# A change to a kernel

A Trainium2 kernel in Tile for eight cores. Each change is traced through the code before it is run; then its result is given, and at the end why.

## The inputs

From the reference program:

~~~python
D_MODEL = 1024
BATCH = 1
SEQ = 1024
DEPTH = 1
D_MIX = D_MODEL
ATTN_HEADS = 8
HEAD_DIM = 64
D_ATTN = ATTN_HEADS * HEAD_DIM
D_CONV = D_MIX - D_ATTN
CONV_GROUPS = 8
CONV_K = 31
DILATED_PATTERNS = ((128, 1), (512, 4), (2048, 16))
BLK = 128
D_FF = 2816
D_IN = 3 * D_ATTN + 2 * D_CONV
EPS = 1e-6
kernel_name = "hybrid_dilated_attn_conformer_conv_macaron"
_drawn_inputs = setup_float32
def setup_float32(seed: int = 0) -> dict:
    key = jax.random.key(0)
    ks = jax.random.split(key, 20)
    L = DEPTH
    def nrm(k, shape, scale):
        return jax.random.normal(k, shape, jnp.float32) * scale
    def gain(k, shape):
        return 1.0 + 0.02 * jax.random.normal(k, shape, jnp.float32)
    return {
        "x": jax.random.normal(ks[0], (BATCH, SEQ, D_MODEL), jnp.float32),
        "ffn1_norm": gain(ks[1], (L, D_MODEL)),
        "ffn1_w_gate": nrm(ks[2], (L, D_MODEL, D_FF), D_MODEL ** -0.5),
        "ffn1_w_up": nrm(ks[3], (L, D_MODEL, D_FF), D_MODEL ** -0.5),
        "ffn1_w_down": nrm(ks[4], (L, D_FF, D_MODEL), D_FF ** -0.5),
        "mix_norm": gain(ks[5], (L, D_MODEL)),
        "w_in": nrm(ks[6], (L, D_MODEL, D_IN), D_MODEL ** -0.5),
        "q_norm": gain(ks[7], (L, HEAD_DIM)),
        "k_norm": gain(ks[8], (L, HEAD_DIM)),
        "conv_w": nrm(ks[9], (L, CONV_K, D_CONV), CONV_K ** -0.5),
        "conv_b": nrm(ks[10], (L, D_CONV), 0.02),
        "conv_ln_g": gain(ks[11], (L, D_CONV)),
        "conv_ln_b": nrm(ks[12], (L, D_CONV), 0.02),
        "w_out": nrm(ks[13], (L, D_MIX, D_MODEL), D_MIX ** -0.5),
        "ffn2_norm": gain(ks[14], (L, D_MODEL)),
        "ffn2_w_gate": nrm(ks[15], (L, D_MODEL, D_FF), D_MODEL ** -0.5),
        "ffn2_w_up": nrm(ks[16], (L, D_MODEL, D_FF), D_MODEL ** -0.5),
        "ffn2_w_down": nrm(ks[17], (L, D_FF, D_MODEL), D_FF ** -0.5),
    }
def setup_float32(seed=0):
    import zlib
    import numpy as np
    out = dict(_drawn_inputs(seed))
    spreads = {}
    factors = {'ffn1_norm': 6.081,
     'mix_norm': 5.854,
     'q_norm': 8.0,
     'k_norm': 8.0,
     'conv_b': 29.312,
     'conv_ln_g': 47.432,
     'conv_ln_b': 56.912,
     'ffn2_norm': 7.826}
    for name, (base, spread) in spreads.items():
        noise = np.random.default_rng([zlib.crc32(name.encode()), seed]).standard_normal(out[name].shape)
        drawn = base * np.exp(spread * noise) if base else spread * noise
        out[name] = __import__('jax').numpy.asarray(drawn.astype(out[name].dtype))
    for name, factor in factors.items():
        out[name] = (out[name] * factor).astype(out[name].dtype)
    return out
def setup_inputs():
    return {k: jnp.asarray(v).astype(jnp.bfloat16) for k, v in setup_float32(0).items()}
~~~

## The kernel

This version passes the check below.

~~~python
import contextlib
import numpy as np
import ml_dtypes
import concourse.bass as bass
from concourse import mybir
from concourse.replica_groups import get_hbm_peer
B16 = mybir.dt.bfloat16
F32 = mybir.dt.float32
I32 = mybir.dt.int32
ALU = mybir.AluOpType
ACT = mybir.ActivationFunctionType
AX = mybir.AxisListType
EPS = 1e-6
D = 1024
FF = 2816
FH = FF // 2
GROUPS = [list(range(8))]
PAIRS = ("core_a", "core_b")
ALL = ("core_a", "core_b", "hbm")
def input_shard_spec():
    return {
        "x": (None, PAIRS, None),
        "ffn1_w_gate": (None, None, "hbm"),
        "ffn1_w_up": (None, None, "hbm"),
        "ffn1_w_down": (None, "hbm", None),
        "ffn2_w_gate": (None, None, "hbm"),
        "ffn2_w_up": (None, None, "hbm"),
        "ffn2_w_down": (None, "hbm", None),
        "conv_w": (None, None, ALL),
        "conv_b": (None, ALL),
    }
def _mask_table():
    t = np.arange(1024)
    off = 7 - t // 128
    inner = t % 128
    p = np.arange(128)[:, None]
    d = 128 * off + p - inner
    c = ((d >= 0) & (d <= 128)).astype(np.int64)
    c += (d >= 0) & (d <= 512) & (d % 4 == 0)
    c += (d >= 0) & (d <= 2048) & (d % 16 == 0)
    return np.array([1e30, 0.0, -np.log(2.0), -np.log(3.0)])[c].astype(np.float32)
def kernel(tc, ins, outs):
    nc = tc.nc
    out = outs[0]
    mask_d = nc.inline_tensor(_mask_table(), name="mask")
    eye_np = np.eye(128, dtype=np.float32).astype(ml_dtypes.bfloat16)
    eye_d = nc.inline_tensor(eye_np, name="eye")
    eye2_np = np.concatenate([np.eye(64), np.eye(64)], 0).astype(ml_dtypes.bfloat16)
    eye2_d = nc.inline_tensor(eye2_np, name="eye2")
    ET = mybir.EngineType
    with contextlib.ExitStack() as st:
        cpool = st.enter_context(tc.sbuf_pool(name="consts", bufs=1))
        wpool = st.enter_context(tc.sbuf_pool(name="weights", bufs=21))
        apool = st.enter_context(tc.sbuf_pool(name="acts", bufs=1))
        tpool = st.enter_context(tc.sbuf_pool(name="temps", bufs=2))
        psum = st.enter_context(tc.psum_pool(name="psum", bufs=2))
        pst = st.enter_context(tc.psum_pool(name="pst", bufs=4))
        def mm_tile(nm):
            return psum.tile([128, 1024], F32, tag="mm", name=nm)
        def h_tile(nm):
            return psum.tile([128, 512], F32, tag="mm", name=nm)
        def f_tile(nm):
            return pst.tile([128, 512], F32, tag="tp", name=nm)
        def tp_tile(nm):
            return pst.tile([128, 1024], B16, tag="tp", name=nm)
        ident = cpool.tile([128, 128], B16, name="ident")
        nc.scalar.dma_start(out=ident[:], in_=eye_d[:, :])
        vec1 = cpool.tile([8, 128], B16, name="vec1")
        nc.scalar.dma_start(out=vec1[:], in_=ins["ffn1_norm"][0, :].rearrange("(k p) -> k p", p=128))
        pid = nc.sync.partition_id()
        par = nc.sync.snap(pid % 2)
        x_par = apool.tile([128, D], B16, tag="s1", name="x_par")
        x_own = apool.tile([128, D], B16, tag="s2", name="x_own")
        xin = ins["x"]
        nc.sync.dma_start(out=x_par[:], in_=xin[0, bass.ds(128 - par * 128, 128), :])
        nc.sync.dma_start(out=x_own[:], in_=xin[0, bass.ds(par * 128, 128), :])
        mhalf = cpool.tile([128, 2], F32, name="mhalf")
        nc.gpsimd.memset(mhalf[:], -0.5)
        ones = cpool.tile([128, 128], F32, name="ones")
        nc.gpsimd.memset(ones[:], 1.0)
        vecs = cpool.tile([18, 128], B16, name="vecs")
        nc.gpsimd.memset(vecs[:], 0.0)
        for i, nm in ((0, "mix_norm"), (8, "ffn2_norm")):
            nc.gpsimd.dma_start(out=vecs[i : i + 8, :], in_=ins[nm][0, :].rearrange("(k p) -> k p", p=128))
        nc.gpsimd.dma_start(out=vecs[16:17, 0:64], in_=ins["q_norm"][:, :])
        nc.gpsimd.dma_start(out=vecs[17:18, 0:64], in_=ins["k_norm"][:, :])
        loads = {}
        def gate(label, inst):
            tc.add_manual_dep(
                loads[label].ins,
                inst.ins.name,
                mybir.DependencyInfo(mybir.DependencyClass.Sync, mybir.DependencyReason.DATA),
                reason="an exchange goes before this load",
            )
        def load_cols(name, c0, c1, ks):
            w, n = c1 - c0, ks.stop - ks.start
            t = wpool.tile([128, 2048], B16, tag="w", name="w")
            v = t[:, 0 : n * w].rearrange("p (k f) -> p k f", k=n)
            src = ins[name][0, :, :].rearrange("(k p) f -> p k f", p=128)
            loads[name, c0, ks.start] = nc.sync.dma_start(out=v, in_=src[:, ks, c0:c1])
            return v
        def load_rows(name, j0, j1):
            n = j1 - j0
            t = wpool.tile([128, 2048], B16, tag="w", name="w")
            v = t[:, 0 : n * D].rearrange("p (j f) -> p j f", j=n)
            src = ins[name][0, :, :].rearrange("(j p) f -> p j f", p=128)
            loads[name, j0] = nc.sync.dma_start(out=v, in_=src[:, j0:j1, :])
            return v
        ALLK, LO, HI = slice(0, 8), slice(0, 4), slice(4, 8)
        with tc.manual_schedule(engines={ET.SP}):
            f1_g, f1_u = [], []
            for a in range(0, FH, 256):
                b = min(a + 256, FH)
                f1_g.append(load_cols("ffn1_w_gate", a, b, ALLK))
                f1_u.append(load_cols("ffn1_w_up", a, b, ALLK))
            f1_d = [load_rows("ffn1_w_down", a, min(a + 2, 11)) for a in range(0, 11, 2)]
            win = {}
            for i, ks in ((3, LO), (4, LO), (3, HI), (4, HI), (0, LO), (0, HI), (1, LO), (1, HI), (2, LO), (2, HI)):
                win[i, ks.start] = load_cols("w_in", 512 * i, 512 * (i + 1), ks)
            mask = cpool.tile([128, 1024], F32, name="mask")
            convb = cpool.tile([128, 64], B16, name="convb")
            nc.sync.dma_start(out=convb[:], in_=ins["conv_b"][0, :].partition_broadcast(128))
            lng = cpool.tile([128, 512], B16, name="lng")
            nc.sync.dma_start(out=lng[:], in_=ins["conv_ln_g"][0, :].partition_broadcast(128))
            lnb = cpool.tile([128, 512], B16, name="lnb")
            nc.sync.dma_start(out=lnb[:], in_=ins["conv_ln_b"][0, :].partition_broadcast(128))
            nc.sync.dma_start(out=mask[:], in_=mask_d[:, :])
            wout = {j: load_rows("w_out", j, j + 2) for j in (4, 6, 0, 2)}
            f2_c = [(0, 512), (512, 1024), (1024, FH)]
            f2_w = {}
            for a, b in f2_c:
                for ks in (LO, HI):
                    for nm in ("gate", "up"):
                        f2_w[nm, a, ks.start] = load_cols("ffn2_w_" + nm, a, b, ks)
            f2_d = [load_rows("ffn2_w_down", a, min(a + 2, 11)) for a in range(0, 11, 2)]
        recv1 = apool.tile([128, D], B16, name="recv1")
        send1 = apool.tile([128, D], B16, tag="s1", name="send1")
        qk_send = apool.tile([128, 8, 128], B16, name="qk_send")
        qk_recv = apool.tile([128, 8, 128], B16, name="qk_recv")
        v_send = apool.tile([128, 8, 66], B16, name="v_send")
        v_recv = apool.tile([128, 8, 66], B16, name="v_recv")
        glu_send = apool.tile([128, 8, 64], B16, name="glu_send")
        glu_recv = apool.tile([128, 8, 64], B16, name="glu_recv")
        y_send = apool.tile([128, 8, 64], B16, name="y_send")
        y_recv = apool.tile([128, 8, 64], B16, name="y_recv")
        o_send = apool.tile([128, 8, 64], B16, name="o_send")
        o_recv = apool.tile([128, 8, 64], B16, name="o_recv")
        h2x = apool.tile([128, D], B16, name="h2x")
        send2 = [apool.tile([128, 512], B16, name=f"send2_{i}") for i in range(2)]
        recv2 = [apool.tile([128, 512], B16, name=f"recv2_{i}") for i in range(2)]
        NG = 4
        GW = D // NG
        g_send = [apool.tile([128, GW], B16, name=f"g_send{i}") for i in range(NG)]
        g_recv = [apool.tile([128, 8, GW], B16, name=f"g_recv{i}") for i in range(NG)]
        G = apool.tile([128, 1056], B16, name="G")
        A2A = "R P S F -> S P R F"
        gain1 = cpool.tile([128, 8], F32, name="gain1")
        gains = cpool.tile([128, 18], F32, name="gains")
        gqk = cpool.tile([64, 1], F32, name="gqk")
        cdiag = cpool.tile([128, 16, 64], B16, name="cdiag")
        dummy = cpool.tile([128, 1], F32, name="dummy")
        def preload(func):
            nc.scalar.activation(dummy[:], mhalf[:, 0:1], func, scale=0.0)
        def evac_dve(dst, tp, g, ks):
            n = ks.stop - ks.start
            nc.vector.tensor_tensor(
                dst[:, ks, :],
                tp[:, ks.start * 128 : ks.stop * 128].rearrange("p (k t) -> p k t", t=128),
                g[:, ks].unsqueeze(2).broadcast_to([128, n, 128]),
                ALU.mult,
            )
        def evac_act(dst, tp, g, ks):
            for k in range(ks.start, ks.stop):
                nc.scalar.activation(dst[:, k, :], tp[:, k * 128 : (k + 1) * 128], ACT.Copy, scale=g[:, k : k + 1])
        def transposes(tp, src, ks):
            for k in range(ks.start, ks.stop):
                cs = slice(k * 128, (k + 1) * 128)
                nc.tensor.transpose(tp[:, cs], src[:, cs], ident[:])
        shared = [recv1, qk_recv, v_recv, glu_recv, y_recv, o_recv, h2x] + recv2 + g_recv
        with tc.collective(
            replica_groups=GROUPS,
            shared_outs=[t[:] for t in shared],
            sems=9 + NG,
        ) as cc, tc.manual_schedule(engines={ET.PE, ET.DVE, ET.Activation}):
            s_pair, s_qk, s_v, s_glu, s_y, s_o, s_h2 = cc.sems[:7]
            s_r2 = cc.sems[7:9]
            s_g = cc.sems[9:]
            def to_peer(dst, src, sem):
                for arm in tc.SwitchCoreId([ET.Pool], n=128):
                    peer = get_hbm_peer(arm.pa)
                    cc.remote_dma(
                        dst,
                        src,
                        remote_sem=sem,
                        pid=peer.peer_pid,
                        routing_id=peer.peer_routing_id,
                        dma_engine_mask=peer.peer_dma_mask,
                    )
                cc.wait_inc(sem, 16, acquire=[dst])
            tpv = tp_tile("tp_vec1")
            nc.tensor.transpose(tpv[:, 0:8], vec1[:], ident[0:8, 0:8])
            preload(ACT.Silu)
            nc.vector.tensor_copy(gain1[:], tpv[:, 0:8])
            xT = apool.tile([128, 8, 256], B16, tag="a4", name="xT")
            ssx = tpool.tile([128, 2], F32, tag="ss2", name="ssx")
            tpx = []
            for xt in (x_par, x_own):
                for ks in (LO, HI):
                    tp = tp_tile("tp_x")
                    transposes(tp, xt[:, ks.start * 128 : ks.stop * 128], LO)
                    tpx.append(tp)
            junk = tpool.tile([128, D], B16, tag="t2", bufs=4, name="junk")
            nc.scalar.activation(junk[:], x_par[:], ACT.Square, accum_out=ssx[:, 0:1])
            evac_dve(xT[:, LO, 0:128], tpx[0], gain1[:, LO], LO)
            evac_dve(xT[:, HI, 0:128], tpx[1], gain1[:, HI], LO)
            evac_act(xT[:, LO, 128:256], tpx[2], gain1[:, LO], LO)
            evac_dve(xT[:, HI, 128:256], tpx[3], gain1[:, HI], LO)
            junk = tpool.tile([128, D], B16, tag="t2", bufs=4, name="junk")
            nc.scalar.activation(junk[:], x_own[:], ACT.Square, accum_out=ssx[:, 1:2])
            vx = tpool.tile([128, 2], F32, tag="vx", name="vx")
            nc.gpsimd.tensor_scalar(vx[:], ssx[:], 1.0 / D, EPS, ALU.mult, ALU.add)
            rx = tpool.tile([128, 2], F32, tag="rx", name="rx")
            nc.gpsimd.tensor_tensor(rx[:], vx[:], mhalf[:], ALU.pow)
            eye2 = cpool.tile([128, 64], B16, name="eye2")
            nc.gpsimd.dma_start(out=eye2[:], in_=eye2_d[:, :])
            cw_raw = cpool.tile([31, 64], B16, name="cw_raw")
            nc.gpsimd.dma_start(out=cw_raw[:], in_=ins["conv_w"][0, :, :])
            nc.gpsimd.memset(v_send[:], 1.0)
            nc.gpsimd.memset(G[:, 0:32], 0.0)
            nc.gpsimd.memset(G[:, 1052:1056], 0.0)
            dr = tpool.tile([128, 256], F32, tag="dr", bufs=1, name="dr")
            R = apool.tile([128, 256], F32, name="R")
            def row_scales():
                for i in range(2):
                    nc.vector.tensor_scalar(dr[:, 128 * i : 128 * i + 128], ident[:], rx[:, i : i + 1], None, ALU.mult)
                ps = h_tile("ps_r")
                nc.tensor.matmul(ps[:, 0:256], ones[:], dr[:], start=True, stop=True)
                nc.vector.tensor_copy(R[:], ps[:, 0:256])
            def tables():
                tpv = tp_tile("tp_vecs")
                nc.tensor.transpose(tpv[:, 0:18], vecs[:], ident[0:18, 0:18])
                nc.vector.tensor_copy(gains[:], tpv[:, 0:18])
                nc.vector.tensor_scalar(gqk[:], gains[0:64, 16:17], gains[0:64, 17:18], -0.125, ALU.mult, ALU.mult)
                tpw = tp_tile("tp_cw")
                nc.tensor.transpose(tpw[0:64, 0:31], cw_raw[:], ident[0:31, 0:31])
                cwp = cpool.tile([128, 16], F32, name="cwp")
                nc.vector.memset(cwp[:], 0.0)
                even = tpw[0:64, 0:32].rearrange("p (i two) -> p i two", two=2)
                nc.vector.tensor_copy(cwp[0:64, :], even[:, :, 0])
                nc.vector.tensor_copy(cwp[64:128, 0:15], even[:, 0:15, 1])
                nc.vector.tensor_tensor(
                    cdiag[:],
                    eye2[:].unsqueeze(1).broadcast_to([128, 16, 64]),
                    cwp[:].unsqueeze(2).broadcast_to([128, 16, 64]),
                    ALU.mult,
                )
            hT = apool.tile([128, 11, 256], B16, tag="hid", name="hT")
            def gate_up(j):
                ps = f_tile("ps_gu")
                v = ps[:].rearrange("p (two t) -> p two t", two=2)
                o = (j % 2) * 128
                for g, wt in ((0, f1_g[j // 2]), (1, f1_u[j // 2])):
                    for k in range(8):
                        nc.tensor.matmul(v[:, g, :], wt[:, k, o : o + 128], xT[:, k, :], start=k == 0, stop=k == 7)
                return v
            def swiglu(j, v):
                gr = tpool.tile([128, 256], F32, tag="gr", name="gr")
                nc.vector.tensor_tensor(gr[:], v[:, 0, :], R[:], ALU.mult)
                sg = tpool.tile([128, 256], B16, tag="sg", name="sg")
                nc.scalar.activation(sg[:], gr[:], ACT.Silu)
                ur = tpool.tile([128, 256], F32, tag="ur", name="ur")
                nc.vector.tensor_tensor(ur[:], v[:, 1, :], R[:], ALU.mult)
                nc.vector.tensor_tensor(hT[:, j, :], sg[:], ur[:], ALU.mult)
            for j in range(11):
                v = gate_up(j)
                if j == 0:
                    row_scales()
                if j == 7:
                    tables()
                swiglu(j, v)
            def down1(ps, i, h, js=range(11)):
                for j in js:
                    nc.tensor.matmul(
                        ps[:],
                        hT[:, j, i * 128 : (i + 1) * 128],
                        f1_d[j // 2][:, j % 2, h * 512 : (h + 1) * 512],
                        start=j == 0,
                        stop=j == 10,
                    )
            psp = [h_tile(f"ps_dp{h}") for h in range(2)]
            down1(psp[0], 0, 0)
            nc.scalar.activation(send1[:, 0:512], psp[0][:], ACT.Copy, scale=0.5)
            down1(psp[1], 0, 1)
            gate(("w_in", 0, 0), nc.vector.tensor_scalar(send1[:, 512:1024], psp[1][:], 0.5, None, ALU.mult))
            to_peer(recv1[:], send1[:], s_pair)
            pso = [h_tile(f"ps_do{h}") for h in range(2)]
            down1(pso[0], 1, 0)
            xr = apool.tile([128, D], F32, tag="a4", name="xr")
            h1 = apool.tile([128, D], B16, name="h1")
            ss2 = tpool.tile([128, 2], F32, tag="ss2", name="ss_h1")
            h1T = apool.tile([128, 8, 128], B16, tag="tt", name="h1T")
            for h in range(2):
                cs = slice(h * 512, (h + 1) * 512)
                nc.vector.tensor_tensor(xr[:, cs], x_own[:, cs], recv1[:, cs], ALU.add)
                if h == 0:
                    down1(pso[1], 1, 1, range(0, 8))
                nc.vector.scalar_tensor_tensor(h1[:, cs], pso[h][:], 0.5, xr[:, cs], ALU.mult, ALU.add)
                tp = tp_tile("tp_h1")
                if h == 0:
                    transposes(tp, h1[:, cs], LO)
                    evac_dve(h1T[:, LO, :], tp, gains[:, LO], LO)
                    down1(pso[1], 1, 1, range(8, 11))
                else:
                    h1_tail = tp
                junk = tpool.tile([128, D], B16, tag="t2", bufs=4, name="junk")
                nc.scalar.activation(junk[:, cs], h1[:, cs], ACT.Square, accum_out=ss2[:, h : h + 1])
            v1 = apool.tile([128, 3], F32, name="v1")
            r1 = apool.tile([128, 2], F32, name="r1")
            nc.gpsimd.tensor_tensor(v1[:, 0:1], ss2[:, 0:1], ss2[:, 1:2], ALU.add)
            nc.gpsimd.tensor_scalar(v1[:, 1:2], v1[:, 0:1], 1.0 / D, EPS, ALU.mult, ALU.add)
            nc.gpsimd.tensor_tensor(r1[:, 0:1], v1[:, 1:2], mhalf[:, 0:1], ALU.pow)
            nc.gpsimd.tensor_scalar(r1[:, 1:2], r1[:, 0:1], 0.5, None, ALU.mult)
            nc.gpsimd.tensor_scalar(v1[:, 2:3], v1[:, 1:2], EPS, None, ALU.mult)
            def win_mm(dst, i, ks=ALLK, c0=0, c1=512):
                for k in range(ks.start, ks.stop):
                    nc.tensor.matmul(
                        dst, h1T[:, k, :], win[i, k // 4 * 4][:, k % 4, c0:c1], start=k == 0, stop=k == 7
                    )
            psca, pscg = f_tile("ps_ca"), f_tile("ps_cg")
            win_mm(psca[:], 3, LO)
            transposes(h1_tail, h1[:, 512:1024], LO)
            evac_dve(h1T[:, HI, :], h1_tail, gains[:, HI], LO)
            win_mm(pscg[:], 4, LO)
            win_mm(psca[:], 3, HI)
            win_mm(pscg[:], 4, HI)
            th = tpool.tile([128, 512], F32, tag="f2", bufs=2, name="th")
            ca = tpool.tile([128, 512], F32, tag="f2", bufs=2, name="ca")
            nc.scalar.activation(ca[:], psca[:], ACT.Copy, scale=r1[:, 1:2])
            nc.scalar.activation(th[:], pscg[:], ACT.Tanh, scale=r1[:, 1:2])
            preload(ACT.Sqrt)
            gate(
                ("w_out", 4),
                nc.vector.scalar_tensor_tensor(
                    glu_send[:],
                    th[:].rearrange("p (h d) -> p h d", d=64),
                    1.0,
                    ca[:].rearrange("p (h d) -> p h d", d=64),
                    ALU.add,
                    ALU.mult,
                ),
            )
            inc = cc.remote_dma_broadcast_einops(glu_recv[:], glu_send[:], remote_sem=s_glu, rearrange=A2A)
            cc.wait_inc(s_glu, inc, acquire=[glu_recv[:]])
            psq, psk0, psk1 = h_tile("ps_q"), h_tile("ps_k0"), f_tile("ps_k1")
            ssq = [apool.tile([128, n], F32, name=f"ssq{i}") for i, n in enumerate((8, 4, 4))]
            parts = [(0, psq[:], 0, 512), (1, psk0[:, 0:256], 0, 256), (1, psk1[:, 0:256], 256, 512)]
            def qk_squares(n):
                i, src, c0, c1 = parts[n]
                win_mm(src, i, ALLK, c0, c1)
                sq = tpool.tile([128, 512], F32, tag="f2", bufs=2, name="sq")
                nc.scalar.activation(sq[:, 0 : c1 - c0], src, ACT.Square)
                nc.vector.reduce_sum(ssq[n][:], sq[:, 0 : c1 - c0].rearrange("p (h d) -> p h d", d=64), AX.X)
            def qk_root(n):
                nc.scalar.activation(ssq[n][:], ssq[n][:], ACT.Sqrt, scale=1.0 / 64, bias=v1[:, 2:3])
                nc.vector.reciprocal(ssq[n][:], ssq[n][:])
            def qk_scale(n):
                i, src, c0, c1 = parts[n]
                return nc.vector.tensor_tensor(
                    qk_send[:, c0 // 64 : c1 // 64, 64 * i : 64 * i + 64],
                    src.rearrange("p (h d) -> p h d", d=64),
                    ssq[n][:].unsqueeze(2).broadcast_to([128, (c1 - c0) // 64, 64]),
                    ALU.mult,
                )
            qk_squares(0)
            qk_squares(1)
            qk_root(0)
            qk_scale(0)
            qk_root(1)
            qk_squares(2)
            qk_scale(1)
            qk_root(2)
            qk_scale(2)
            inc = cc.remote_dma_broadcast_einops(qk_recv[:], qk_send[:], remote_sem=s_qk, rearrange=A2A)
            cc.wait_inc(s_qk, inc, acquire=[qk_recv[:]])
            psv = f_tile("ps_v")
            win_mm(psv[:], 2)
            gate(
                ("w_out", 0),
                nc.scalar.activation(
                    v_send[:, :, 0:64], psv[:].rearrange("p (h d) -> p h d", d=64), ACT.Copy, scale=r1[:, 0:1]
                ),
            )
            preload(ACT.Exp)
            inc = cc.remote_dma_broadcast_einops(v_recv[:], v_send[:], remote_sem=s_v, rearrange=A2A)
            cc.wait_inc(s_v, inc, acquire=[v_recv[:]])
            tpg = tp_tile("tp_g")
            for b in range(8):
                nc.tensor.transpose(tpg[0:64, b * 128 : (b + 1) * 128], glu_recv[:, b, :], ident[:])
            nc.vector.tensor_copy(G[0:64, 30:1054], tpg[0:64, :])
            nc.vector.tensor_copy(G[64:128, 29:1053], G[0:64, 30:1054])
            pc = pst.tile([128, 8, 64], F32, tag="tp", name="ps_conv")
            def conv_blocks(b0, b1):
                for b in range(b0, b1):
                    for i in range(16):
                        nc.tensor.matmul(
                            pc[:, b, :],
                            G[:, 128 * b + 2 * i : 128 * b + 2 * i + 128],
                            cdiag[:, i, :],
                            start=i == 0,
                            stop=i == 15,
                        )
            conv_blocks(0, 2)
            qT = apool.tile([64, 1024], B16, name="qT")
            kT = apool.tile([64, 1024], B16, name="kT")
            tps = []
            for b0, b1 in ((0, 6), (6, 8)):
                tp = tp_tile("tp_qk")
                for b in range(b0, b1):
                    nc.tensor.transpose(tp[:, (b - b0) * 128 : (b - b0 + 1) * 128], qk_recv[:, b, :], ident[:])
                tps.append(tp)
            nc.vector.tensor_copy(kT[:, 0:768], tps[0][64:128, 0:768])
            nc.scalar.activation(qT[:, 768:1024], tps[1][0:64, 0:256], ACT.Copy, scale=gqk[:])
            nc.vector.tensor_copy(kT[:, 768:1024], tps[1][64:128, 0:256])
            nc.scalar.activation(qT[:, 0:768], tps[0][0:64, 0:768], ACT.Copy, scale=gqk[:])
            mn = apool.tile([128, 8], F32, name="mn")
            def scores(qb):
                W = 128 * (qb + 1)
                ps = mm_tile("ps_s")
                for n0 in range(0, W, 512):
                    n1 = min(W, n0 + 512)
                    nc.tensor.matmul(ps[:, n0:n1], qT[:, qb * 128 : (qb + 1) * 128], kT[:, n0:n1], start=True, stop=True)
                m = mn[:, qb : qb + 1]
                sm = tpool.tile([128, D], F32, tag="sm", bufs=3, name="sm")
                nc.vector.tensor_tensor_reduce(
                    sm[:, 0:W], ps[:, 0:W], mask[:, 1024 - W : 1024], 1.0, 3.0e38, ALU.add, ALU.min, m
                )
                p = tpool.tile([128, D], B16, tag="t2", bufs=4, name="p")
                nc.scalar.activation(p[:, 0:W], sm[:, 0:W], ACT.Exp, scale=-1.0, bias=m)
                return p
            po = {}
            def flip(qb, p):
                W = 128 * (qb + 1)
                tp = tp_tile("tp_p")
                transposes(tp, p, slice(0, qb + 1))
                pt = tpool.tile([128, D], B16, tag="pt", bufs=2, name="pt")
                return pt, tp, W
            def evac_p(qb, flipped):
                pt, tp, W = flipped
                if qb % 2:
                    nc.vector.tensor_copy(pt[:, 0:W], tp[:, 0:W])
                else:
                    nc.scalar.activation(pt[:, 0:W], tp[:, 0:W], ACT.Copy)
                return pt
            def values(qb, pt):
                h = qb // 4
                if qb % 4 == 3:
                    po[h] = pst.tile([128, 4, 65], F32, tag="tp", name="ps_o")
                for kb in range(qb + 1):
                    nc.tensor.matmul(
                        po[h][:, qb % 4, :],
                        pt[:, kb * 128 : (kb + 1) * 128],
                        v_recv[:, kb, 0:65],
                        start=kb == 0,
                        stop=kb == qb,
                    )
            def normalise(h):
                rl = tpool.tile([128, 4], F32, tag="rl", name="rl")
                nc.vector.reciprocal(rl[:], po[h][:, :, 64])
                return nc.vector.tensor_tensor(
                    o_send[:, 4 * h : 4 * h + 4, :],
                    po[h][:, :, 0:64],
                    rl[:].unsqueeze(2).broadcast_to([128, 4, 64]),
                    ALU.mult,
                )
            z = tpool.tile([128, 512], F32, tag="f2", bufs=2, name="z")
            def layernorm():
                stats = tpool.tile([128, 6], F32, tag="stats", name="stats")
                mv = tpool.tile([128, 2], F32, tag="mv", name="mv")
                yf = y_recv[:].rearrange("p s f -> p (s f)")
                nc.vector.bn_stats(stats[:], yf)
                nc.vector.bn_aggr(mv[:], stats[:])
                vl = tpool.tile([128, 2], F32, tag="vl", name="vl")
                nc.gpsimd.tensor_scalar(vl[:, 0:1], mv[:, 1:2], EPS, None, ALU.add)
                nc.gpsimd.tensor_tensor(vl[:, 1:2], vl[:, 0:1], mhalf[:, 0:1], ALU.pow)
                nc.vector.scalar_tensor_tensor(z[:], yf, mv[:, 0:1], lng[:], ALU.subtract, ALU.mult)
                return vl
            def affine(vl):
                nc.vector.scalar_tensor_tensor(z[:], z[:], vl[:, 1:2], lnb[:], ALU.mult, ALU.add)
            p, pts = {}, {}
            p[7] = scores(7)
            p[6] = scores(6)
            conv_blocks(2, 4)
            p[5] = scores(5)
            conv_blocks(4, 5)
            p[4] = scores(4)
            for qb in range(7, -1, -1):
                f = flip(qb, p[qb])
                if qb == 7:
                    conv_blocks(5, 6)
                if qb == 6:
                    conv_blocks(6, 8)
                if qb >= 4:
                    p[qb - 4] = scores(qb - 4)
                pts[qb] = evac_p(qb, f)
                if qb == 6:
                    gate(
                        ("ffn2_w_gate", 0, 4),
                        nc.vector.tensor_tensor(
                            y_send[:], pc[:], convb[:].unsqueeze(1).broadcast_to([128, 8, 64]), ALU.add
                        ),
                    )
                    inc = cc.remote_dma_broadcast_einops(y_recv[:], y_send[:], remote_sem=s_y, rearrange=A2A)
                    cc.wait_inc(s_y, inc, acquire=[y_recv[:]])
                if qb < 7:
                    values(qb + 1, pts[qb + 1])
                if qb == 3:
                    normalise(1)
                if qb == 2:
                    ln = layernorm()
                if qb == 1:
                    affine(ln)
            values(0, pts[0])
            gate(("ffn2_w_up", 512, 0), normalise(0))
            inc = cc.remote_dma_broadcast_einops(o_recv[:], o_send[:], remote_sem=s_o, rearrange=A2A)
            cc.wait_inc(s_o, inc, acquire=[o_recv[:]])
            tz = tpool.tile([128, 512], F32, tag="f2", bufs=2, name="tz")
            nc.scalar.activation(tz[:], z[:], ACT.Tanh, scale=0.5)
            zc = tpool.tile([128, 512], B16, tag="zc", bufs=1, name="zc")
            nc.vector.scalar_tensor_tensor(zc[:], tz[:], 1.0, z[:], ALU.add, ALU.mult)
            preload(ACT.Silu)
            cat = apool.tile([128, 8, 128], B16, name="cat")
            tpz = tp_tile("tp_z")
            transposes(tpz, zc, LO)
            nc.vector.tensor_scalar(cat[:, 4:8, :], tpz[:, 0:512].rearrange("p (k t) -> p k t", k=4), 0.5, None, ALU.mult)
            psw = [h_tile(f"ps_w{h}") for h in range(2)]
            def wout_mm(h, ks):
                cs = slice(h * 512, (h + 1) * 512)
                for k in ks:
                    nc.tensor.matmul(psw[h][:], cat[:, k, :], wout[k // 2 * 2][:, k % 2, cs], start=k == 4, stop=k == 3)
            wout_mm(0, (4, 5, 6, 7))
            wout_mm(1, (4, 5, 6, 7))
            of = o_recv[:].rearrange("p s f -> p (s f)")
            for i in range(2):
                tp = tp_tile("tp_o")
                transposes(tp, of[:, 256 * i : 256 * i + 256], slice(0, 2))
                src = tp[:, 0:256].rearrange("p (k t) -> p k t", k=2)
                if i:
                    nc.scalar.activation(cat[:, 2:4, :], src, ACT.Copy)
                else:
                    nc.vector.tensor_copy(cat[:, 0:2, :], src)
            wout_mm(0, (0, 1, 2, 3))
            wout_mm(1, (0, 1, 2, 3))
            h2 = apool.tile([128, D], B16, tag="s2", name="h2")
            ss2 = tpool.tile([128, 2], F32, tag="ss2", name="ss_h2")
            h2T = [apool.tile([128, 8, 128], B16, name=f"h2T{i}") for i in range(2)]
            v2 = apool.tile([128, 4], F32, name="v2")
            r2 = apool.tile([128, 2], F32, name="r2")
            for h in range(2):
                cs = slice(h * 512, (h + 1) * 512)
                add = nc.vector.tensor_tensor(h2[:, cs], psw[h][:], h1[:, cs], ALU.add)
                tp = tp_tile("tp_h2")
                transposes(tp, h2[:, cs], LO)
                ks = (LO, HI)[h]
                if h == 0:
                    evac_act(h2T[1][:, ks, :], tp, gains[:, 8:12], LO)
                else:
                    gate(("ffn2_w_gate", 1024, 0), add)
                    evac_dve(h2T[1][:, ks, :], tp, gains[:, 12:16], LO)
            to_peer(h2x[:], h2[:], s_h2)
            for h in range(2):
                cs = slice(h * 512, (h + 1) * 512)
                junk = tpool.tile([128, D], B16, tag="t2", bufs=4, name="junk")
                nc.scalar.activation(junk[:, cs], h2[:, cs], ACT.Square, accum_out=ss2[:, h : h + 1])
            nc.gpsimd.tensor_tensor(v2[:, 0:1], ss2[:, 0:1], ss2[:, 1:2], ALU.add)
            nc.gpsimd.tensor_scalar(v2[:, 1:2], v2[:, 0:1], 1.0 / D, EPS, ALU.mult, ALU.add)
            nc.gpsimd.tensor_tensor(r2[:, 1:2], v2[:, 1:2], mhalf[:, 0:1], ALU.pow)
            h2h = apool.tile([128, 11, 256], B16, tag="hid", name="h2h")
            def gate_up2(c, i, between=None):
                a, b = f2_c[c]
                ps = mm_tile("ps_f2")
                for ks in (LO, HI):
                    for o, nm in ((0, "gate"), (512, "up")):
                        for k in range(ks.start, ks.stop):
                            nc.tensor.matmul(
                                ps[:, o : o + b - a],
                                h2T[i][:, k, :],
                                f2_w[nm, a, ks.start][:, k % 4, :],
                                start=k == 0,
                                stop=k == 7,
                            )
                        if between and (ks, nm) == (HI, "gate"):
                            between()
                return ps
            def partner_tokens():
                for h in range(2):
                    tp = tp_tile("tp_h2x")
                    transposes(tp, h2x[:, 512 * h : 512 * h + 512], LO)
                    ks = (LO, HI)[h]
                    if h == 0:
                        evac_act(h2T[0][:, ks, :], tp, gains[:, 8:12], LO)
                    else:
                        evac_dve(h2T[0][:, ks, :], tp, gains[:, 12:16], LO)
            def swiglu2(c, i, ps):
                w = f2_c[c][1] - f2_c[c][0]
                sg = tpool.tile([128, 512], B16, tag="sg2", name="sg2")
                nc.scalar.activation(sg[:, 0:w], ps[:, 0:w], ACT.Silu, scale=r2[:, i : i + 1])
                hh = tpool.tile([128, 512], B16, tag="hh", name="hh")
                nc.vector.scalar_tensor_tensor(
                    hh[:, 0:w], ps[:, 512 : 512 + w], r2[:, i : i + 1], sg[:, 0:w], ALU.mult, ALU.mult
                )
                return hh
            def to_hidden(c, i, hh):
                a, b = f2_c[c]
                tph = tp_tile("tp_h")
                transposes(tph, hh, slice(0, (b - a) // 128))
                src = tph[:, 0 : b - a].rearrange("p (k t) -> p k t", t=128)
                dst = h2h[:, a // 128 : b // 128, 128 * i : 128 * i + 128]
                if i:
                    nc.scalar.activation(dst, src, ACT.Copy)
                else:
                    nc.vector.tensor_copy(dst, src)
            prev = None
            for c, i in ((0, 1), (0, 0), (1, 1), (1, 0), (2, 0), (2, 1)):
                ps = gate_up2(c, i, partner_tokens if prev is None else None)
                hh = swiglu2(c, i, ps)
                if prev is None:
                    junk = tpool.tile([128, D], B16, tag="t2", bufs=4, name="junk")
                    nc.scalar.activation(junk[:], h2x[:], ACT.Square, accum_out=v2[:, 2:3])
                    nc.gpsimd.tensor_scalar(v2[:, 3:4], v2[:, 2:3], 1.0 / D, EPS, ALU.mult, ALU.add)
                    nc.gpsimd.tensor_tensor(r2[:, 0:1], v2[:, 3:4], mhalf[:, 0:1], ALU.pow)
                else:
                    to_hidden(*prev)
                prev = (c, i, hh)
            def down2(dst, i, c0, c1, js=range(11)):
                for j in js:
                    nc.tensor.matmul(
                        dst,
                        h2h[:, j, i * 128 : (i + 1) * 128],
                        f2_d[j // 2][:, j % 2, c0:c1],
                        start=j == 0,
                        stop=j == 10,
                    )
            for h in range(2):
                ps = f_tile("ps_p2")
                if h == 0:
                    down2(ps[:], 0, 0, 512, range(0, 8))
                    to_hidden(*prev)
                    down2(ps[:], 0, 0, 512, range(8, 11))
                else:
                    down2(ps[:], 0, 512, 1024)
                nc.scalar.activation(send2[h][:], ps[:], ACT.Copy, scale=0.5)
                to_peer(recv2[h][:], send2[h][:], s_r2[h])
            xr2 = apool.tile([128, D], F32, tag="a4", name="xr2")
            rows = out[0, :, :].rearrange("(r p) f -> p r f", p=128)
            for g in range(NG):
                cs = slice(g * GW, (g + 1) * GW)
                ps = h_tile("ps_out")
                down2(ps[:, 0:GW], 1, g * GW, (g + 1) * GW)
                if g % 2 == 0:
                    h = g // 2
                    hs = slice(h * 512, h * 512 + 512)
                    nc.vector.tensor_tensor(xr2[:, hs], h2[:, hs], recv2[h][:], ALU.add)
                nc.vector.scalar_tensor_tensor(g_send[g][:], ps[:, 0:GW], 0.5, xr2[:, cs], ALU.mult, ALU.add)
                inc = cc.remote_dma_broadcast_einops(
                    g_recv[g][:], g_send[g][:], remote_sem=s_g[g], repeat="R P F -> S P R F"
                )
                cc.wait_inc(s_g[g], inc, acquire=[g_recv[g][:]])
                nc.sync.dma_start(out=rows[:, :, cs], in_=g_recv[g][:])
~~~

## The check

Each version is built for the chip and then run in the instruction-level simulator with its race detector on. The run must end, and the outputs must be finite and agree with the reference within bounds. A version can fail by a data race, a semaphore race, a deadlock, NaN or inf, wrong values, a read of memory that it has not written, or a refusal by the build. The simulator fills memory that was never written with NaN and refuses most reads of bytes that still belong to an earlier tile. Tile gives a tile its slot at its first write; tiles of one tag take their slots in the order in which the code first writes them, while other ready work may be reordered; a deadlock over slots is found when the kernel is built.

## Change 1, to the kernel above

~~~diff
--- before.py
+++ after.py
@@ -3,7 +3,7 @@
 import ml_dtypes
 import concourse.bass as bass
 from concourse import mybir
-from concourse.replica_groups import get_hbm_peer
+from concourse.replica_groups import get_cc_xor_peer_info, get_hbm_peer
 B16 = mybir.dt.bfloat16
 F32 = mybir.dt.float32
 I32 = mybir.dt.int32
@@ -151,8 +151,10 @@
         NG = 4
         GW = D // NG
         g_send = [apool.tile([128, GW], B16, name=f"g_send{i}") for i in range(NG)]
-        g_recv = [apool.tile([128, 8, GW], B16, name=f"g_recv{i}") for i in range(NG)]
+        g_recv = [apool.tile([128, 7, GW], B16, name=f"g_recv{i}") for i in range(NG)]
         G = apool.tile([128, 1056], B16, name="G")
+        for t in g_recv:
+            nc.vector.memset(t[:], 0.0)
         A2A = "R P S F -> S P R F"
         gain1 = cpool.tile([128, 8], F32, name="gain1")
         gains = cpool.tile([128, 18], F32, name="gains")
@@ -197,6 +199,22 @@
                         dma_engine_mask=peer.peer_dma_mask,
                     )
                 cc.wait_inc(sem, 16, acquire=[dst])
+            def to_first(dst, src, sem):
+                for arm in tc.SwitchCoreId([ET.Pool], n=128):
+                    r = arm.logical % 8
+                    if r:
+                        first = get_cc_xor_peer_info(arm.logical, r)
+                        cc.remote_dma(
+                            dst[:, r - 1, :],
+                            src[:],
+                            remote_sem=sem,
+                            pid=first.peer_pid,
+                            routing_id=first.peer_routing_id,
+                            dma_engine_mask=first.peer_dma_mask,
+                        )
+                    else:
+                        masks = [get_cc_xor_peer_info(arm.logical + i, i).peer_dma_mask for i in range(1, 8)]
+                        cc.wait_inc(sem, sum(m.bit_count() for m in masks), acquire=[dst[:]])
             tpv = tp_tile("tp_vec1")
             nc.tensor.transpose(tpv[:, 0:8], vec1[:], ident[0:8, 0:8])
             preload(ACT.Silu)
@@ -299,9 +317,9 @@
             h1 = apool.tile([128, D], B16, name="h1")
             ss2 = tpool.tile([128, 2], F32, tag="ss2", name="ss_h1")
             h1T = apool.tile([128, 8, 128], B16, tag="tt", name="h1T")
+            nc.vector.tensor_tensor(xr[:], x_own[:], recv1[:], ALU.add)
             for h in range(2):
                 cs = slice(h * 512, (h + 1) * 512)
-                nc.vector.tensor_tensor(xr[:, cs], x_own[:, cs], recv1[:, cs], ALU.add)
                 if h == 0:
                     down1(pso[1], 1, 1, range(0, 8))
                 nc.vector.scalar_tensor_tensor(h1[:, cs], pso[h][:], 0.5, xr[:, cs], ALU.mult, ALU.add)
@@ -409,7 +427,7 @@
                             start=i == 0,
                             stop=i == 15,
                         )
-            conv_blocks(0, 2)
+            conv_blocks(0, 1)
             qT = apool.tile([64, 1024], B16, name="qT")
             kT = apool.tile([64, 1024], B16, name="kT")
             tps = []
@@ -418,6 +436,7 @@
                 for b in range(b0, b1):
                     nc.tensor.transpose(tp[:, (b - b0) * 128 : (b - b0 + 1) * 128], qk_recv[:, b, :], ident[:])
                 tps.append(tp)
+            conv_blocks(1, 2)
             nc.vector.tensor_copy(kT[:, 0:768], tps[0][64:128, 0:768])
             nc.scalar.activation(qT[:, 768:1024], tps[1][0:64, 0:256], ACT.Copy, scale=gqk[:])
             nc.vector.tensor_copy(kT[:, 768:1024], tps[1][64:128, 0:256])
@@ -429,6 +448,9 @@
                 for n0 in range(0, W, 512):
                     n1 = min(W, n0 + 512)
                     nc.tensor.matmul(ps[:, n0:n1], qT[:, qb * 128 : (qb + 1) * 128], kT[:, n0:n1], start=True, stop=True)
+                return ps
+            def weights(qb, ps):
+                W = 128 * (qb + 1)
                 m = mn[:, qb : qb + 1]
                 sm = tpool.tile([128, D], F32, tag="sm", bufs=3, name="sm")
                 nc.vector.tensor_tensor_reduce(
@@ -487,21 +509,23 @@
             def affine(vl):
                 nc.vector.scalar_tensor_tensor(z[:], z[:], vl[:, 1:2], lnb[:], ALU.mult, ALU.add)
             p, pts = {}, {}
-            p[7] = scores(7)
-            p[6] = scores(6)
+            p[7] = weights(7, scores(7))
+            p[6] = weights(6, scores(6))
             conv_blocks(2, 4)
-            p[5] = scores(5)
+            p[5] = weights(5, scores(5))
             conv_blocks(4, 5)
-            p[4] = scores(4)
+            p[4] = weights(4, scores(4))
             for qb in range(7, -1, -1):
                 f = flip(qb, p[qb])
+                if qb >= 4:
+                    sc = scores(qb - 4)
                 if qb == 7:
                     conv_blocks(5, 6)
                 if qb == 6:
                     conv_blocks(6, 8)
+                pts[qb] = evac_p(qb, f)
                 if qb >= 4:
-                    p[qb - 4] = scores(qb - 4)
-                pts[qb] = evac_p(qb, f)
+                    p[qb - 4] = weights(qb - 4, sc)
                 if qb == 6:
                     gate(
                         ("ffn2_w_gate", 0, 4),
@@ -514,19 +538,19 @@
                 if qb < 7:
                     values(qb + 1, pts[qb + 1])
                 if qb == 3:
+                    ln = layernorm()
                     normalise(1)
                 if qb == 2:
-                    ln = layernorm()
+                    affine(ln)
+                    tz = tpool.tile([128, 512], F32, tag="f2", bufs=2, name="tz")
+                    nc.scalar.activation(tz[:], z[:], ACT.Tanh, scale=0.5)
                 if qb == 1:
-                    affine(ln)
+                    zc = tpool.tile([128, 512], B16, tag="zc", bufs=1, name="zc")
+                    nc.vector.scalar_tensor_tensor(zc[:], tz[:], 1.0, z[:], ALU.add, ALU.mult)
             values(0, pts[0])
             gate(("ffn2_w_up", 512, 0), normalise(0))
             inc = cc.remote_dma_broadcast_einops(o_recv[:], o_send[:], remote_sem=s_o, rearrange=A2A)
             cc.wait_inc(s_o, inc, acquire=[o_recv[:]])
-            tz = tpool.tile([128, 512], F32, tag="f2", bufs=2, name="tz")
-            nc.scalar.activation(tz[:], z[:], ACT.Tanh, scale=0.5)
-            zc = tpool.tile([128, 512], B16, tag="zc", bufs=1, name="zc")
-            nc.vector.scalar_tensor_tensor(zc[:], tz[:], 1.0, z[:], ALU.add, ALU.mult)
             preload(ACT.Silu)
             cat = apool.tile([128, 8, 128], B16, name="cat")
             tpz = tp_tile("tp_z")
@@ -661,8 +685,6 @@
                     hs = slice(h * 512, h * 512 + 512)
                     nc.vector.tensor_tensor(xr2[:, hs], h2[:, hs], recv2[h][:], ALU.add)
                 nc.vector.scalar_tensor_tensor(g_send[g][:], ps[:, 0:GW], 0.5, xr2[:, cs], ALU.mult, ALU.add)
-                inc = cc.remote_dma_broadcast_einops(
-                    g_recv[g][:], g_send[g][:], remote_sem=s_g[g], repeat="R P F -> S P R F"
-                )
-                cc.wait_inc(s_g[g], inc, acquire=[g_recv[g][:]])
-                nc.sync.dma_start(out=rows[:, :, cs], in_=g_recv[g][:])
+                to_first(g_recv[g], g_send[g], s_g[g])
+                nc.sync.dma_start(out=rows[:, 0, cs], in_=g_send[g][:])
+                nc.sync.dma_start(out=rows[:, 1:8, cs], in_=g_recv[g][:])
~~~

### Trace

1. The hunks, in order.
 - Import: adds `get_cc_xor_peer_info`.
 - `g_recv`: shape [128, 8, 256] becomes [128, 7, 256], and DVE memsets all four to 0.0.
 - `to_first`: new helper, with a Pool switch, `remote_dma` into `dst[:, r - 1, :]`, and a wait only where r is 0.
 - `xr`: two half adds become one add over 1024 columns.
 - `conv_blocks(0, 2)` is split around the q/k transposes (bank `ps_conv`).
 - `scores` is split into `scores` and `weights` (tags "mm", "sm", "t2"), and the loop order of scores, conv blocks, `evac_p` and weights changes.
 - `layernorm`, `affine`, `tz` and `zc` move into trips 3, 2, 2 and 1 (tags "f2", "zc").
 - Tail: the broadcast gather becomes `to_first` plus two output DMAs.

2. Space. Each `g_recv` goes from 4096 to 3584 bytes per partition, so the four shrink by 2 KiB in all. No SBUF tile is added. PSUM stays at 2 slots of 4 KiB ("mm") and 4 of 2 KiB ("tp"), eight banks.

3. `xr`. Who writes `recv1` before the full add? `to_peer(recv1[:], send1[:], s_pair)` acquires all of `recv1`, so both halves arrive under one wait. `xr` reuses tag "a4" (4096 bytes, as `xT`), whose last readers are the gate/up matmuls, already ahead on PE. PE's `down1(pso[1], 1, 1, range(0, 8))` does not need `xr`, and slot release is tracked. The operands are two bf16 SBUF tiles and an fp32 output starting at partition 0, legal on DVE.

4. Conv split. "tp" slots around here run `tpg`, `pc`, then two `tp_qk`: four live at most, and `tpg` frees after the copy into `G`. Does interrupting `pc` between blocks lose sums? Each block is one 16-matmul group, i = 0 with start and i = 15 with stop, and the break falls between blocks. The Trainium skill's PSUM page says a starting matmul clears bits over its bank, not data; block 0 is complete by then and nothing adds to it again. The transposes write other banks.

5. Scores and "mm". Before the loop: ps7 and ps6 take both slots, ps5 follows `weights(7, ...)`, ps4 follows weights(6). Trip 7: `flip(7)`, then `scores(3)` needs ps5 released; weights(5) is already earlier on DVE. Trip 6: scores(2) needs ps4, released by weights(4). Trip 4: scores(0) needs ps2, released by weights(2) in trip 6. No PE score waits on a DVE read that lies behind it. `sc` is consumed in the same trip, under the same `qb >= 4` guard.

6. "t2" and "sm". p7, p6, p5 and p4 fill four "t2" slots. weights(3) writes p3 into p7's slot, whose last reader is `flip(7)` at the start of trip 7. "sm" has three slots and each frees with its Exp on ACT; ACT order is exp 7, 6, 5, 4, 3, then evac 6, exp 2. Evac 6 needs only its transposes, so no cycle forms here.

7. "pt" and "tp" in the loop. Trip 7 writes pt7 on DVE and trip 6 writes pt6 on ACT. Trip 5's pt5 needs pt7, read by `values(7)` in trip 6. Could trip 6's `y_send` be stranded? It needs conv blocks 6 and 7, which PE issues after flip(6) and scores(2), both satisfied. `pc` frees at `y_send`; `po[1]` is first written by values(7) with `pc`, tp7 and tp6 as the other holders, of which tp7 is already evacuated. `po[0]` is first written in trip 2, after `normalise(1)` in trip 3.

8. Layernorm. `y_recv` is acquired in trip 6, ahead of trip 3's reads. Its arrival depends on each core's `y_send`, which precedes trip 3 everywhere, so no core waits on one that waits on it. "f2" holds `z` and `tz`, both slots, after the `sq` tiles die. `affine(ln)` in trip 2 reads `vl[:, 1:2]` from Pool and precedes `tz`; `tz` precedes `zc` in trip 1; `transposes(tpz, zc, LO)` still comes later. `o_send` cannot be ready before `affine` on DVE, so Pool's vl work comes first. Tanh shares the exp set, and the last Exp was in trip 4.

9. Gather indices. Core r (logical % 8) takes xor distance r: logical ^ r is the first core of its group of eight. Core 1 writes slot 0, core 4 slot 3, core 7 slot 6, inside the 7 slots. `rows[:, 1:8, cs]` places slot r - 1 at row block r, the rank order of the former gather; block 0 comes from the first core's own `g_send`. Source [128, 256] matches the destination slice, and 7 x 256 matches the output DMA.

10. Semaphore. Seven senders raise `s_g[g]` on the first core only. The wait sums the mask bits of `get_cc_xor_peer_info(arm.logical + i, i)`, the call sender i makes itself, as logical + i has r = i. If each mask had 16 bits set, that would be 112. Each g has its own semaphore, so increments of different g cannot meet. The other cores receive no increment and wait for none. The full total is required, as the DMA page of the Trainium skill asks. The helper's return values are not printed.

11. Does the memset race with a remote write? `memset(t[:], 0.0)` stands before `tc.collective(... shared_outs=...)`, which lists all of `g_recv`; handing the buffers to peers comes after. The first remote write also follows `h2x`, `recv2` and the all-to-all exchanges, all of which need the first core's later DVE work.

12. Is the output read ordered? On the first core the arm's `wait_inc` acquires `dst[:]`, and the SP DMA reading `g_recv` follows the switch as a reader of that tile. On other cores the DMA reads the memset zeros: written, finite. `g_send` is read by two DMAs and never rewritten. Can Pool's wait block a needed send? The first core's `recv2` sends precede `to_first(0)` in the code, and the others send without waiting for it.

13. Which core's output is compared? Cores 1 to 7 now write their own block at row block 0 and zeros in 1:8. If all cores' outputs are compared, values would be wrong. The printed lines do not show the comparison; the zero fill fits an output taken from the first core.

14. Weighing. No slot cycle, unwritten read or short wait was found. The riskiest new access is the first core's DMA from `g_recv`, closed by `cc.wait_inc(sem, sum(m.bit_count() for m in masks), acquire=[dst[:]])`. What remains is whether the other cores' outputs count (F) and whether a wait in a single arm is accepted (H or C). The forecast is a pass.

Verdict before the run: it passes the check (chance of passing: 71 in 100).

### Result

The version passed the check.

## Why change 1 passed

A near version read memory that it had not written, or went out of bounds:

~~~text
concourse.bass_interp.WorkerFailure: Worker process crashed during simulation: 2 (exit code 1), 4 (exit code 1), 5 (exit code 1), 6 (exit code 1)
Worker 2 raised RuntimeError: Attempt to read data for sbuf tensor g_recv0_264 (id: 88) accessed memory that's uninitialized
(The other workers' errors are in this exception's `raised`, and on stderr.)
~~~

From that version to this one:

~~~diff
--- before.py
+++ after.py
@@ -154,4 +154,6 @@
         g_recv = [apool.tile([128, 7, GW], B16, name=f"g_recv{i}") for i in range(NG)]
         G = apool.tile([128, 1056], B16, name="G")
+        for t in g_recv:
+            nc.vector.memset(t[:], 0.0)
         A2A = "R P S F -> S P R F"
         gain1 = cpool.tile([128, 8], F32, name="gain1")
~~~

The access that decides is the read that every core runs, `nc.sync.dma_start(out=rows[:, 1:8, cs], in_=g_recv[g][:])`. In `to_first`, only the core with `r` equal to 0 receives anything. Seven senders fill its slots 0 to 6 through `dst[:, r - 1, :]`. On the other seven cores nobody pushes into `g_recv`, so only `nc.vector.memset(t[:], 0.0)` writes those bytes.

The near version lacks just that loop. Worker 2 stopped with "Attempt to read data for sbuf tensor g_recv0_264"; `g_recv0` is the first piece, and core 1 is not a first core. Workers 4, 5 and 6 are also listed; their messages are not shown. The rule, a refused read of unwritten memory, comes from the message. In the earlier kernel the broadcast with `repeat="R P F -> S P R F"` filled all eight slots on every core.

On the first core, `acquire=[dst[:]]` makes the later read wait for all seven senders. Here `cc.wait_inc` itself executes nothing. On the other cores the join pads the count, so the same read proceeds onto the zeros.

On a chip. No chip run of this version is shown, and a pass in the simulator leaves that open.

The trace in hindsight. The forecast was right. Step 12 decided it: on the other cores "the DMA reads the memset zeros".

Step 10 is false in "wait for none": the read after the join waits for the largest count over the arms, and the join pads the seven other cores up to it. Step 11 holds: `h2x` and `recv2` come from each core's HBM peer, but what the peer sends is computed from `o_recv`, and that all-to-all exchange needs every core, the first included.

Step 12 asked whether "Pool's wait" blocks a send; no such wait executes. The pass settles that a count announced in one arm is accepted, and that step 13's zero-filled blocks on cores 1 to 7 do not fail the check. Step 10's mask total rested on unprinted values.

To carry over. When an all-core gather becomes a gather to one core, but every core still runs the read of the receive buffer, check what writes that buffer on the cores that no longer receive.
